# A change to a kernel

A Trainium2 kernel in Tile. Each change is traced through the code before it is run; then its result is given, and at the end why.

## The inputs

From the reference program:

~~~python
D_MODEL = 1024
BATCH = 1
SEQ = 512
DEPTH = 2
DEC_BATCH = 8
DEC_SEQ = 8
PAST_LEN = 2048
PAGE_SIZE = 128
HEAD_DIM = 64
N_HEADS_A = 8
DILATED_PATTERNS = ((128, 1), (512, 4), (2048, 16))
WIN_A = 2048
N_HEADS_B = 8
N_KV_B = 2
GQA_GROUP = N_HEADS_B // N_KV_B
WIN_B = 128
BLOCK = 128
ROPE_THETA = 10000.0
D_A = N_HEADS_A * HEAD_DIM
D_BQ = N_HEADS_B * HEAD_DIM
D_BKV = N_KV_B * HEAD_DIM
D_IN_ATTN = 3 * D_A + D_BQ + 2 * D_BKV
D_ATTN_OUT = D_A + D_BQ
D_C = D_MODEL
SSM_GROUP = 16
N_SSM_GROUPS = D_C // SSM_GROUP
SSM_STATE = 64
D_FF = ((8 * D_MODEL // 3 + 255) // 256) * 256
N_ATTN_LAYERS = (DEPTH + 1) // 2
N_SSM_LAYERS = DEPTH // 2
DN_ALPHA = (2 * DEPTH) ** 0.25
DN_BETA = (8 * DEPTH) ** -0.25
FFN_RES = 0.5
LN_EPS = 1e-5
ATTN_SCALE = HEAD_DIM ** -0.5
DT_MIN = 1e-3
DT_MAX = 1e-1
kernel_name = 'hybrid_dilated_swa_s5_decode_step'
~~~

The reference program's inputs, by name, type and shape:

~~~text
x_prompt: float32 [1, 512, 1024]
x_sample: float32 [8, 8, 1024]
cache_a_k: float32 [1, 8, 2048, 8, 64]
cache_a_v: float32 [1, 8, 2048, 8, 64]
cache_b_k: float32 [1, 8, 128, 2, 64]
cache_b_v: float32 [1, 8, 128, 2, 64]
state_c_re: float32 [1, 8, 64, 64]
state_c_im: float32 [1, 8, 64, 64]
ln_g: float32 [2, 3, 1024]
ln_b: float32 [2, 3, 1024]
ffn_w_gate: float32 [2, 2, 1024, 2816]
ffn_w_up: float32 [2, 2, 1024, 2816]
ffn_w_down: float32 [2, 2, 2816, 1024]
attn_w_in: float32 [1, 1024, 2304]
attn_sinks: float32 [1, 8]
attn_w_out: float32 [1, 1024, 1024]
ssm_w_in: float32 [1, 1024, 1024]
ssm_lambda_re: float32 [1, 64, 64]
ssm_lambda_im: float32 [1, 64, 64]
ssm_log_dt: float32 [1, 64]
ssm_b_re: float32 [1, 64, 64, 16]
ssm_b_im: float32 [1, 64, 64, 16]
ssm_c_re: float32 [1, 64, 16, 64]
ssm_c_im: float32 [1, 64, 16, 64]
ssm_d: float32 [1, 1024]
ssm_w_glu: float32 [1, 1024, 1024]
ssm_b_glu: float32 [1, 1024]
ssm_w_out: float32 [1, 1024, 1024]
~~~

## The kernel

This version passes the check below. Parts that the changes do not touch are left out, as marked.

~~~python
import math
from collections import deque
from contextlib import ExitStack
import numpy as np
import concourse.bass as bass
import concourse.tile as tile
from concourse import mybir
from concourse._compat import with_exitstack
F32 = mybir.dt.float32
F32R = mybir.dt.float32r
I32 = mybir.dt.int32
AF = mybir.ActivationFunctionType
OP = mybir.AluOpType
AX = mybir.AxisListType
PSUM = bass.MemoryType.PSUM
D = 1024
NK = 8
PARTS = (6, 8, 8)
TOK = 576
# ... lines 20 to 25 left out
ALPHA = 4.0 ** 0.25
# ... lines 27 to 37 left out
class Weights:
    def __init__(self, tc, raw_pool, nraw):
# ... lines 40 to 44 left out
        self.units = []
# ... lines 46 to 50 left out
    def slots(self, n):
        self.target = n
        self.try_close()
        while len(self.pools) < n:
            i = len(self.pools)
            cm = self.tc.tile_pool(name=f"w{i}", bufs=1, side="right", reuse_waits="tile")
            self.pools.append((cm, cm.__enter__()))
            self.free.append((i, self.clock - 9))
# ... lines 59 to 65 left out
    def add(self, units):
        self.units.extend(units)
        return units
    def dma(self):
        while self.i_dma < len(self.units) and self.i_dma - self.i_split < self.nraw:
            u = self.units[self.i_dma]
# ... lines 72 to 79 left out
    def split(self):
        u = self.units[self.i_split]
# ... lines 82 to 88 left out
        self.nc.scalar.copy(u.h[:, w], u.raw[:, w])
        self.nc.vector.tensor_tensor(u.l[:, w], u.raw[:, w], u.h[:, w].bitcast(F32), op=OP.subtract)
# ... lines 91 to 102 left out
    def used(self, u):
        u.uses -= 1
        if not u.uses:
            self.free.append((u.slot, self.clock))
            self.try_close()
class Track:
    def __init__(self):
# ... lines 110 to 113 left out
        self.wait = 0
    def add(self, gens, width=1, gap=1, whole=False):
        self.phases.append((deque(gens), width, gap, whole))
    def busy(self):
        return bool(self.live or self.todo or self.phases)
    def step(self):
        self.wait -= 1
# ... lines 121 to 124 left out
        if self.todo and len(self.live) < self.width and self.wait <= 0:
            g = self.todo.popleft()
            self.live.append(g)
            self.go(g)
            self.wait = self.gap
# ... lines 130 to 134 left out
def k_rows(ap2, k0, nk, c0, nc_):
    return ap2[k0 * 128:(k0 + nk) * 128, c0:c0 + nc_].rearrange("(k p) c -> p k c", p=128)
def build(ctx, tc, a, upto=99):
    nc = tc.nc
    ctx.enter_context(tc.manual_schedule())
    cst = ctx.enter_context(tc.tile_pool(name="cst", bufs=1))
    rawp = ctx.enter_context(tc.tile_pool(name="rawp", bufs=4))
# ... lines 142 to 146 left out
    def abank():
        return aux.tile([128, 512], F32, name="aux")
    W = Weights(tc, rawp, 4)
    W.slots(5)
    ident = cst.tile([128, 128], F32, name="ident")
    nc.sync.dma_start(ident, a["c_ident"])
    onesm = cst.tile([128, 128], F32, name="onesm")
    nc.vector.memset(onesm, 1.0 / D)
    ones2 = cst.tile([128, 128], F32, name="ones2")
    nc.vector.memset(ones2, 2.0 / D)
# ... lines 157 to 159 left out
    r = cst.tile([128, NK, TOK], F32, name="r")
    xh = cst.tile([128, NK, TOK], F32R, name="xh")
    xl = cst.tile([128, NK, TOK], F32R, name="xl")
    lng = cst.tile([128, 48], F32, name="lng")
    lnb = cst.tile([128, 48], F32, name="lnb")
    def whole(width, n=1024):
        return lambda raw: raw[:, :n].rearrange("p (k c) -> p k c", c=width)
    def cols(w, k0, nk, c0, uses):
        return Unit(nk * 128, [(whole(128, nk * 128), k_rows(w, k0, nk, c0, 128))], uses)
    def ffn_gu(l, s, i, uses):
        c0 = sum(PARTS[:i])
        return [W.add([cols(a[n][l, s], 0, NK, c * 128, uses) for n in ("ffn_w_gate", "ffn_w_up")])
                for c in range(c0, c0 + PARTS[i])]
    def ffn_dn(l, s, i, uses):
        return W.add([cols(a["ffn_w_down"][l, s], sum(PARTS[:i]), PARTS[i], o * 128, uses) for o in range(NK)])
    def ffn_units(l, s, uses=2):
        return [(ffn_gu(l, s, i, uses), ffn_dn(l, s, i, uses)) for i in range(len(PARTS))]
    def square_units(w, uses=2):
        return W.add([cols(w, 0, NK, c * 128, uses) for c in range(NK)])
    KINDS = (("va", 1024), ("va", 1280), ("qa", 0), ("qa", 256), ("ka", 512), ("ka", 768),
             ("kv", 2048), ("qb", 1536), ("qb", 1664))
    def in_units(uses, which=range(9)):
        w = a["attn_w_in"][0]
        us = []
        for i in which:
            kind, c0 = KINDS[i]
            pair = []
            for h in range(2):
# ... lines 188 to 192 left out
                pair.append(Unit(1024, src, uses))
            us.append((i, W.add(pair)))
        return us
    def out_units(uses):
        wo = a["attn_w_out"][0]
        us = []
        for c in range(NK):
            cs = slice(c * 128, (c + 1) * 128)
            src = [(whole(128, 512), wo[0:512, cs].rearrange("(k p) c -> p k c", p=128))]
            for kv in range(2):
                ps = slice(kv * 64, (kv + 1) * 64)
                src.append((lambda raw, ps=ps: raw[ps, 512:].rearrange("p (k c) -> p k c", c=128),
                            wo[512 + kv * 256:768 + kv * 256, cs].rearrange("(g d) c -> d g c", d=64)))
            us.append(Unit(1024, src, uses))
        return W.add(us)
    bg = deque()
    lo = [Track(), Track()]
    rate = [1, 1]
    ticks = [0]
    def lo_drain():
        while any(t.busy() for t in lo):
            for t in lo:
                t.step()
    def step_bg():
        if bg:
            try:
                next(bg[0])
            except StopIteration:
                bg.popleft()
    def drain_bg():
        while bg:
            step_bg()
    def hook():
        if bg:
            step_bg()
        else:
            ticks[0] += 1
            for t, n in zip(lo, rate):
                for _ in range(n if n >= 1 else int(ticks[0] * n % 1 < n)):
                    t.step()
    class LN:
        def __init__(self, g, idx, final=False):
            self.g, self.idx, self.final = g, idx, final
            self.n = g.stop - g.start
            self.acc = None
            self.s = None
            self.late = None
            self.first = self.early()
        def t(self, name, bufs=1):
# ... lines 242 to 258 stand in the diff
            self.flush()
            if self.acc is None:
                self.acc = sq
            else:
                self.late = sq
        def flush(self):
            if self.late is not None:
# ... lines 266 to 286 stand in the diff
            rstd = self.t("lnr")
# ... lines 288 to 309 stand in the diff
            for k in range(nk):
                nc.tensor.matmul(ps, u.h[:, ws(k)], th[:, k, g], start=k == 0, stop=False)
                nc.tensor.matmul(ps, u.l[:, ws(k)], th[:, k, g], start=False, stop=False)
            for k in range(nk):
                nc.tensor.matmul(ps, u.h[:, ws(k)], tl[:, k, g], start=False, stop=k == nk - 1)
            return
        for k in range(nk):
            nc.tensor.matmul(ps, u.h[:, ws(k)], th[:, k, g], start=k == 0, stop=False)
            nc.tensor.matmul(ps, u.h[:, ws(k)], tl[:, k, g], start=False, stop=False)
            nc.tensor.matmul(ps, u.l[:, ws(k)], th[:, k, g], start=False, stop=k == nk - 1)
    def run(order, units, th, tl, nk, evac, fresh=False):
        for c, g in order:
            u = units[c]
            W.need(u)
            ps = bank()[:, :g.stop - g.start]
            product(ps, u, th, tl, nk, g, fresh)
            W.used(u)
            W.pump()
            evac(ps, c, g)
            hook()
    def turns(lo_, hi, first=None):
        first = lo_ if first is None else first
        return ([(c, g) for g in (GA, GB) for c in range(lo_, first)] +
                [(c, g) for c in range(first, hi) for g in (GA, GB)])
    def warm_sqrt():
        nc.scalar.activation(warm, eps, AF.Sqrt)
    def ln_evac(evac, lns):
        def ev(ps, c, g):
            ln = lns[g.start]
            if c == 4:
                for _ in ln.first:
                    pass
# ... lines 342 to 348 stand in the diff
        run(turns(0, 4), units, th, tl, nk, ev)
        drain_bg()
        bg.append(la.first)
        bg.append(lb.first)
        step_bg()
        run([(c, GA) for c in range(4, 8)], units, th, tl, nk, ev)
        drain_bg()
        bg.append(la.finish(1))
# ... lines 357 to 365 stand in the diff
        run([(c, g) for c in range(4)], units, th, tl, nk, ev)
        drain_bg()
        bg.append(ln.first)
# ... lines 369 to 375 stand in the diff
    def ev_add(ps, c, g):
        nc.vector.tensor_tensor(r[:, c, g], r[:, c, g], ps, op=OP.add)
    def gu_run(order, gu, hh, hl, fresh=False, off=0):
        for c, g in order:
            n = g.stop - g.start
            pg = bank()[:, :n]
            pu = bank()[:, :n]
            for u, ps in zip(gu[c], (pg, pu)):
                W.need(u)
                product(ps, u, xh, xl, NK, g, fresh)
                W.used(u)
                W.pump()
                if ps is pg:
                    sg = wk.tile([128, HALF], F32, name="sg")[:, :n]
                    nc.scalar.activation(sg, pg, AF.Silu)
                    hook()
            hf = wk.tile([128, HALF], F32, name="hf")[:, :n]
            nc.vector.tensor_tensor(hf, sg, pu, op=OP.mult)
            t = slice(g.start - off, g.stop - off)
# ... lines 395 to 401 stand in the diff
            W.slots(nslots)
            for i, (gu, dn) in enumerate(units):
                nh = PARTS[i]
                if i == 0:
                    gu_run([(c, GA) for c in range(ahead)], gu, hh, hl, True)
                    gu_run([(c, GB) for c in range(ahead)], gu, hh, hl, True)
                    if side:
                        lo[0].add([side()])
                    gu_run(turns(ahead, nh), gu, hh, hl)
                    drain_bg()
                    W.slots(during)
                else:
                    gu_run(turns(0, nh), gu, hh, hl)
                if i + 1 < len(PARTS):
                    run(turns(0, 8), dn, hh, hl, nh, ev_half)
# ... lines 417 to 424 stand in the diff
            hl = hp.tile([128, max(PARTS), n], F32R, name="hl")
            sl = slice(0, n)
            for i, (gu, dn) in enumerate(units):
                nh = PARTS[i]
                gu_run([(c, g) for c in range(nh)], gu, hh, hl, i == 0, g.start)
                if i + 1 < len(PARTS):
                    run_local(dn, hh, hl, nh, g, ev_half, range(8))
                else:
                    if before_last:
                        before_last()
                    ln = LN(g, lnidx)
                    ev = ln_evac(ev_half, {g.start: ln})
                    warm_sqrt()
                    run_local(dn, hh, hl, nh, g, ev, range(4))
                    drain_bg()
                    bg.append(ln.first)
# ... lines 441 to 447 stand in the diff
        for c in chunks:
            u = units[c]
            W.need(u)
            ps = bank()[:, :n]
            product(ps, u, hh, hl, nk, slice(0, n))
            W.used(u)
            W.pump()
            evac(ps, c, g)
            hook()
    cp = [0]
    def copy(dst, src):
        cp[0] ^= 1
        if cp[0]:
            nc.scalar.copy(dst, src)
        else:
            nc.vector.tensor_copy(dst, src)
# ... lines 464 to 468 left out
    def load_x():
        with tc.tile_pool(name="xin", bufs=5, side="right") as xin:
            lnrows = xin.tile([48, 2, 128], F32, name="lnrows", bufs=1)
            xt = []
            for i, (t0, n, p0) in enumerate(TILES):
                t = xin.tile([128, D], F32, name="xt")
                nc.sync.dma_start(t[:n], rows_of(i, xs, xp))
                xt.append(t)
                if i == 1:
                    W.dma()
            nc.sync.dma_start(lnrows[:, 0], a["ln_g"].rearrange("l s (k p) -> (l s k) p", p=128))
            nc.sync.dma_start(lnrows[:, 1], a["ln_b"].rearrange("l s (k p) -> (l s k) p", p=128))
            for i, (t0, n, p0) in enumerate(TILES):
                for h in range(2):
# ... lines 483 to 485 left out
                    pv = ps.rearrange("p (k n) -> p k n", k=4)[:, :, :n]
                    ks, ts = slice(4 * h, 4 * h + 4), slice(t0, t0 + n)
                    nc.scalar.copy(xh[:, ks, ts], pv)
                    nc.vector.tensor_tensor(xl[:, ks, ts], pv, xh[:, ks, ts].bitcast(F32), op=OP.subtract)
                    nc.vector.tensor_scalar(r[:, ks, ts], pv, ALPHA, None, op0=OP.mult)
# ... lines 491 to 494 left out
            ps = abank()
            for j, t in ((0, lng), (1, lnb)):
                nc.tensor.transpose(ps[:, j * 64:j * 64 + 48], lnrows[:, j], ident[:48, :48])
                nc.vector.tensor_copy(t, ps[:, j * 64:j * 64 + 48])
    def write_y():
        with tc.tile_pool(name="yout", bufs=3) as yp:
            for i, (t0, n, p0) in enumerate(TILES):
                y = yp.tile([128, D], F32, name="yt")
                for h in range(2):
# ... lines 504 to 506 left out
                    copy(y[:n, h * 512:(h + 1) * 512], ps[:n])
                dst = rows_of(i, a["y_sample"].rearrange("b l d -> (b l) d"), a["y_prompt"][0])
                nc.sync.dma_start(dst, y[:n])
    def put_o(ps, c, t):
        nc.scalar.copy(xh[:, c, t], ps)
        nc.vector.tensor_tensor(xl[:, c, t], ps, xh[:, c, t].bitcast(F32), op=OP.subtract)
    def attention(in_a, in_b, out_a, out_b, ffn_a):
# ... lines 514 to 544 left out
        rp = st_k.enter_context(tc.tile_pool(name="rp", bufs=2, side="right", reuse_waits="tile"))
# ... lines 546 to 550 left out
        def rope(ps, n, i, nh, swap=False):
            w = nh * 64
# ... lines 553 to 555 left out
            cb = cos[:n, i].unsqueeze(1).to_broadcast([n, nh, 64])
# ... lines 557 to 559 left out
            for t in range(2):
                sb = sin[:n, i, t * 32:(t + 1) * 32].unsqueeze(1).to_broadcast([n, nh, 32])
# ... lines 562 to 569 left out
        def turn(src, n, dst, scale):
# ... lines 571 to 573 left out
            nc.scalar.activation(dst, ps[:, :len(src) * 128].rearrange("p (j t) -> p j t", t=128)[:, :, :n], AF.Copy, scale=scale)
        def in_job(pair, i, fresh):
            t0, n, p0 = TILES[i]
            ps = bank()[:n, :256]
            for u in pair:
                W.need(u)
            mms = []
            for k in range(NK):
                u, ws = pair[k // 4], slice(k % 4 * 256, (k % 4 + 1) * 256)
                x, y = xh[:, k, t0:t0 + n], xl[:, k, t0:t0 + n]
# ... lines 584 to 588 left out
            for u in pair:
                W.used(u)
            return ps
        def in_post(ui, i, ps):
# ... lines 593 to 603 left out
            if kind == "va":
                dst = v_s[:, cs] if smp else v[:, p, cs]
                nc.scalar.copy(dst, ps)
                nc.gpsimd.dma_start(flat("new_a_v")[:, cs], dst)
                return
            if kind == "kv":
                dst = vb_s if smp else vb[:, p]
                nc.scalar.copy(dst, ps[:, 128:])
# ... lines 612 to 615 left out
                d = kb_s.unsqueeze(1) if smp else kbT[:, tt].unsqueeze(1)
                pend.append(lambda: turn([rot], n, d, 1.0))
# ... lines 618 to 624 left out
            elif kind == "ka":
# ... lines 626 to 628 left out
            pend.append(lambda: turn([rot[:, 0:128], rot[:, 128:256]], n, d, 1.0 if kind == "ka" else 0.125))
            if kind == "qa" and smp:
                nc.gpsimd.dma_start(d_q[:, cs], rot)
        def in_run(units, tiles, fresh=0):
            for m, (ui, pair) in enumerate(units):
                for i in tiles:
# ... lines 635 to 637 left out
                    W.pump()
# ... lines 639 to 647 left out
        def softmax(s, n, w):
            m = sm.tile([128, 2], F32, name="st", bufs=8)
            den = sm.tile([128, 2], F32, name="st", bufs=8)
            nc.vector.tensor_reduce(m, s[:, :, :n], axis=AX.X, op=OP.max)
            nc.vector.tensor_scalar(m, m, -1.0, None, op0=OP.mult)
            for h in range(2):
                nc.scalar.activation(s[:, h, :n], s[:, h, :n], AF.Exp, bias=m[:, h:h + 1], accum_out=den[:, h:h + 1])
            nc.vector.reciprocal(den, den)
            for h in range(2):
                nc.scalar.activation(s[:, h, :w], s[:, h, :w], AF.Identity, scale=den[:, h:h + 1])
        def turn_p(s, nj):
            pt = sm.tile([128, 4, 2, 128], F32, name="pt")
            for j in range(0, nj, 2):
# ... lines 661 to 666 left out
                copy(pt[:, j:j + jn].rearrange("p j h q -> p (j h q)"), ps[:, :jn * 256])
# ... lines 668 to 718 left out
        def far_keys():
            todo = [(l, t) for l in range(8) for t in range(6)]
            ks, qs = deque(), deque()
            def load(i):
                if i < len(todo):
                    l, t = todo[i]
                    if t == 0:
                        qb = kp.tile([128, 512], F32, name="qb", bufs=2)
                        nc.sync.dma_start(qb, d_q.rearrange("(b l) c -> b l c", l=8)[:, l].unsqueeze(1).to_broadcast([8, 16, 512]))
                        qs.append(qb)
                    kc = kp.tile([128, 512], F32, name="kc")
                    nc.sync.dma_start(kc, far_rows(a["cache_a_k"], t, l, 1))
                    ks.append(kc)
            load(0)
            load(1)
            yield
            for i, (l, t) in enumerate(todo):
                if t == 0:
                    q = qs.popleft()
                load(i + 2)
                kc = ks.popleft()
                nc.vector.tensor_tensor(kc, kc, q, op=OP.mult)
                nc.vector.tensor_reduce(s_o[:, t, :, l], kc.rearrange("p (h d) -> p h d", d=64), axis=AX.X, op=OP.add)
                yield
        def sample_b(sa):
# ... lines 744 to 756 left out
            for b in range(0, 8, 4):
# ... lines 758 to 760 left out
                copy(kt[:, b:b + 4].rearrange("p b k -> p (b k)"), ps)
# ... lines 762 to 765 left out
            for b0 in (0, 3, 6):
# ... lines 767 to 772 left out
                nc.vector.tensor_tensor(s[:, b0:b0 + nb, :136], ps[:64, :nb * 136].rearrange("p (b k) -> p b k", k=136),
                                        bias_sb.unsqueeze(1).to_broadcast([64, nb, 136]), op=OP.add)
            nc.vector.tensor_copy(s[:, :, 136:137].rearrange("p b o -> p (b o)"), sinkr.to_broadcast([64, 8]))
            m = sa.tile([64, 8], F32, name="bm", bufs=1)
            den = sa.tile([64, 8], F32, name="bden", bufs=1)
            nc.vector.tensor_reduce(m, s, axis=AX.X, op=OP.max)
            nc.vector.tensor_tensor(s, s, m.unsqueeze(2).to_broadcast([64, 8, 137]), op=OP.subtract)
            nc.scalar.activation(s, s, AF.Exp)
            nc.vector.tensor_reduce(den, s, axis=AX.X, op=OP.add)
            nc.vector.reciprocal(den, den)
            nc.vector.tensor_tensor(s, s, den.unsqueeze(2).to_broadcast([64, 8, 137]), op=OP.mult)
# ... lines 784 to 789 left out
            copy(pt.rearrange("p b m -> p (b m)"), ps)
# ... lines 791 to 796 left out
            nc.vector.tensor_tensor(pb, ps.unsqueeze(1).to_broadcast([64, 8, 64]), mask[:64, 8:].unsqueeze(2).to_broadcast([64, 8, 64]), op=OP.mult)
# ... lines 798 to 802 left out
            pv = ps.rearrange("p (b g l) -> p g b l", b=8, l=8)
            for kv in range(2):
                rw = slice(kv * 64, (kv + 1) * 64)
                for g in range(4):
                    o = pv[rw, kv * 4 + g]
                    hi = xh[rw, 4 + g, SMP].rearrange("p (b l) -> p b l", l=8)
                    lo_ = xl[rw, 4 + g, SMP].rearrange("p (b l) -> p b l", l=8)
                    nc.scalar.copy(hi, o)
                    nc.vector.tensor_tensor(lo_, o, hi.bitcast(F32), op=OP.subtract)
        def sample_tasks(sa):
            ot = abank().rearrange("p (j b m) -> p j b m", j=4, b=8)
# ... lines 814 to 826 left out
            def far_scores():
                for t in range(0, 6, 3):
# ... lines 829 to 831 left out
                    nc.scalar.activation(so[:, t:t + 3].rearrange("p t b k -> p (t b k)"), ps[:64, :384], AF.Copy, scale=0.125)
            def near(b):
                kw, bk = kws.pop(b), blks[b % 2]
                kts = []
                for t in range(4):
# ... lines 837 to 840 left out
                    copy(kt.rearrange("p j k -> p (j k)"), ps)
                    kts.append(kt)
# ... lines 843 to 863 left out
                nc.vector.tensor_reduce(m, s, axis=AX.X, op=OP.max)
                nc.vector.tensor_scalar(m, m, -1.0, None, op0=OP.mult)
                nc.scalar.activation(s, s, AF.Exp, bias=m, accum_out=den)
                nc.vector.reciprocal(den, den)
                nc.scalar.activation(s[:, :512], s[:, :512], AF.Identity, scale=den)
# ... lines 869 to 879 left out
                copy(pt.rearrange("p t m -> p (t m)"), ps[:, :256])
# ... lines 881 to 896 left out
            def spread(pof, t):
                pb = sa.tile([128, 8, 64], F32, name="pb", tag="kt", bufs=4)
                nc.gpsimd.tensor_tensor(pb, pof[:, t * 64:(t + 1) * 64].unsqueeze(1).to_broadcast([128, 8, 64]),
                                        mask[:, :8].unsqueeze(2).to_broadcast([128, 8, 64]), op=OP.mult)
                return pb
            def far_values():
# ... lines 903 to 905 left out
                nc.vector.tensor_tensor(pnb, ps.unsqueeze(1).to_broadcast([64, 8, 64]), mask[:64, 8:].unsqueeze(2).to_broadcast([64, 8, 64]), op=OP.mult)
# ... lines 907 to 910 left out
                nc.scalar.copy(pof, pob[:, :384])
                pb = spread(pof, 0)
# ... lines 913 to 919 left out
                for t in range(6):
                    pv = pb.rearrange("p b (h l) -> p b h l", l=8)
                    if t < 5:
                        pb = spread(pof, t + 1)
                    for l2 in range(4):
                        i = t * 4 + l2
                        vc = far.pop(i)
                        for l in (2 * l2, 2 * l2 + 1):
                            for j in range(4):
                                nc.tensor.matmul(ot[:, j].rearrange("p b (h l) -> p b h l", l=8)[:, :, :, l],
                                                 vc[:, l - 2 * l2, j * 128:(j + 1) * 128], pv[:, :, 2 * j:2 * j + 2, l],
# ... lines 931 to 937 left out
                for h in range(2):
                    rw = slice(h * 64, (h + 1) * 64)
                    o = ot[rw, :, :, h * 8:(h + 1) * 8]
                    hi = xh[rw, 0:4, SMP].rearrange("p j (b l) -> p j b l", l=8)
                    lo_ = xl[rw, 0:4, SMP].rearrange("p j (b l) -> p j b l", l=8)
                    nc.scalar.copy(hi, o)
                    nc.vector.tensor_tensor(lo_, o, hi.bitcast(F32), op=OP.subtract)
# ... lines 945 to 951 left out
        def samples(*sts):
            while lo[1].busy():
# ... lines 954 to 958 left out
            lo[0].add(n, 5, 2)
            lo[0].add(f, 1, 1, True)
# ... lines 961 to 963 left out
        left = [16]
# ... lines 965 to 967 left out
        lo[0].add([counted(g) for p in (0, 1) for g in prompt_tasks(prompt_a, p) + prompt_tasks(prompt_b, p)], 4)
        in_run(in_b[:2], (2, 3, 4))
        in_flush()
        lo[1].add([far_keys()])
        in_run(in_b[2:8], (2, 3, 4))
        while left[0]:
            lo[0].step()
        st_q.close()
        end_group(GA, out_a, xh, xl, NK, ev_add, 1, wait=2)
# ... lines 977 to 980 left out
        lo[0].add([g for f in (prompt_a, prompt_b) for p in (2, 3) for g in prompt_tasks(f, p)], 4)
        lo[0].add([samples(st_f, st_m, st_p)], 1, 1, True)
        def out_b_now():
            lo_drain()
            st_s.close()
            end_group(GB, out_b, xh, xl, NK, ev_add, 1, wait=1)
        ffn_group(ffn_a, GA, 2, out_b_now, wait=1)
    dram = ctx.enter_context(tc.tile_pool(name="dr", bufs=1, space=bass.MemoryType.DRAM))
    d_q = dram.tile([64, 512], F32, name="d_q")
    d_e = dram.tile([8, 128, 1024], F32, name="d_e")
    d_f = dram.tile([8, 128, 1024], F32, name="d_f")
    d_t = dram.tile([8, 128, 1024], F32, name="d_t")
    d_w = dram.tile([8, 128, 1024], F32, name="d_w")
# ... lines 994 to 996 left out
    def ssm_pre():
        st = ExitStack()
        pre = st.enter_context(tc.tile_pool(name="pre", bufs=1, side="right", reuse_waits="tile"))
# ... lines 1000 to 1004 left out
        def ts(o, x, s1, s2=None, op0=OP.mult, op1=None):
# ... lines 1006 to 1026 left out
        ps = bank()
# ... lines 1028 to 1034 left out
        def exp(o, v):
            w = y
            ts(w, v, 88.0, -87.0, OP.min, OP.max)
            ts(k, w, 1.0 / math.log(2.0), magic, OP.mult, OP.add)
            ts(k, k, -magic, op0=OP.add)
# ... lines 1040 to 1042 left out
            ts(k, k, 127.0, 2.0 ** 23, OP.add, OP.mult)
            V.tensor_copy(e2, k)
            ts(o, w, 1.0 / math.factorial(8))
# ... lines 1046 to 1055 left out
        ts(k, y, 1.0 / (2 * math.pi), magic, OP.mult, OP.add)
        ts(k, k, -magic, op0=OP.add)
# ... lines 1058 to 1063 left out
        ts(y, y, top, -top, OP.min, OP.max)
        co, si = t64("co"), t64("si")
        nc.scalar.activation(si, y, AF.Sin)
        ts(x, y, -1.0)
        tt(x, x, y, OP.max)
        nc.scalar.activation(co, x, AF.Sin, scale=-1.0, bias=half_pi)
# ... lines 1070 to 1072 left out
        def cmul(orr, oi, ar, ai, br, bi, shape):
# ... lines 1074 to 1077 left out
            tt(u2, ai, bi, OP.mult)
            tt(v1, u1, u2, OP.subtract)
            tt(u1, ar, bi, OP.mult)
# ... lines 1081 to 1088 left out
        u3 = lambda t: t.unsqueeze(2)
# ... lines 1090 to 1093 left out
        b2 = lambda t, i, n: e(t, i).to_broadcast([128, 64, n])
# ... lines 1095 to 1107 left out
        for j in range(8):
# ... lines 1109 to 1114 left out
            ts(x, x, -0.5, 1.5, OP.mult, OP.add)
# ... lines 1116 to 1122 left out
        V.reciprocal(x, x)
        nr = k
        ts(u3(nr), e(pr, 1), -1.0, op0=OP.add)
# ... lines 1126 to 1132 left out
        tt(fi, fi, y, OP.subtract)
# ... lines 1134 to 1137 left out
        def load(ch):
            gs = slice(ch * 8, ch * 8 + 8)
            bx = pre.tile([128, 8, 16], F32, name="bx", bufs=2)
            by = pre.tile([128, 8, 16], F32, name="by", bufs=2)
            cin = pre.tile([128, 2, 2, 64], F32, name="cin", bufs=2)
            dsk = pre.tile([16, 8, 16], F32, name="dsk", bufs=2)
            br, bi, cre, cim = (a[n][0, gs] for n in ("ssm_b_re", "ssm_b_im", "ssm_c_re", "ssm_c_im"))
            for t, top_, bot in ((bx, br, bi), (by, bi, br)):
                q.dma_start(t[:64], top_.rearrange("g p n -> p g n"))
                q.dma_start(t[64:], bot.rearrange("g p n -> p g n"))
            for i, j, src in ((0, 0, cre), (0, 1, cim), (1, 0, cim), (1, 1, cre)):
                q.dma_start(cin[:, i, j], src.rearrange("g n p -> (g n) p"))
            dd = a["ssm_d"]
            q.dma_start(dsk.rearrange("p g n -> p (g n)"), bass.AP(tensor=dd.tensor, offset=dd.offset + ch * 128, ap=[[0, 16], [1, 128]]))
            return bx, by, cin, dsk
        nxt = load(0)
        yield
        for ch in range(8):
            gs = slice(ch * 8, ch * 8 + 8)
            bx, by, cin, dsk = nxt
            if ch < 7:
                nxt = load(ch + 1)
# ... lines 1160 to 1162 left out
            ts(by[:64], by[:64], -1.0)
# ... lines 1164 to 1166 left out
            nc.scalar.activation(cw.rearrange("p g n -> p (g n)"), ps[:, 128:256], AF.Copy, scale=-1.0)
# ... lines 1168 to 1171 left out
            frb = fr[:, gs].unsqueeze(2).to_broadcast([128, 8, 16])
            fib = fi[:, gs].unsqueeze(2).to_broadcast([128, 8, 16])
# ... lines 1174 to 1178 left out
            tt(b2_, b2_, bt, OP.subtract)
# ... lines 1180 to 1182 left out
            pk = lambda p, k0: p[:, gs, k0:k0 + 8].unsqueeze(3).to_broadcast([128] + big)
            bb = lambda t: t.unsqueeze(2).to_broadcast([128] + big)
# ... lines 1185 to 1194 left out
            q.dma_start(d_f[ch], out.rearrange("p g m -> p (g m)"))
            yield
            out = pre.tile([128, 8, 128], F32, name="out", bufs=2)
            for h in range(2):
# ... lines 1199 to 1201 left out
                nc.scalar.copy(out[:, 4 * h:4 * h + 4].rearrange("p g m -> p (g m)"), ps)
            q.dma_start(d_e[ch], out.rearrange("p g m -> p (g m)"))
# ... lines 1204 to 1207 left out
            pv = ps[:, :128].rearrange("p (g n) -> p g n", n=16)
            nc.scalar.copy(t7[:, ch], pv)
            tt(dsk, dsk, ident[:16, :16].unsqueeze(1).to_broadcast([16, 8, 16]), OP.mult)
            tt(t7[:16, ch], t7[:16, ch], dsk, OP.add)
# ... lines 1212 to 1216 left out
            for j in range(6):
# ... lines 1218 to 1220 left out
                wrb = wr[:, gs, j:j + 1].to_broadcast([128, 8, n])
                wib = wi[:, gs, j:j + 1].to_broadcast([128, 8, n])
# ... lines 1223 to 1225 left out
                tt(tw[:, 0, :, n:2 * n], u1, u2, OP.subtract)
# ... lines 1227 to 1232 left out
            q.dma_start(d_w[ch], tw.rearrange("p x g c -> p (x g c)"))
            yield
        for t in range(8):
            r0 = 16 * (7 - t)
            dst = d_t.rearrange("c p (t j) -> t p c j", t=8)[t]
            q.dma_start(dst[r0:], t7[:128 - r0].rearrange("p c g n -> p c (g n)"))
            if r0:
                q.dma_start(dst[:r0], zero[:r0].unsqueeze(1).to_broadcast([r0, 8, 128]))
# ... lines 1241 to 1243 left out
    def ssm_stage(w_in, w_glu, w_out):
        st = ExitStack()
        sp = st.enter_context(tc.tile_pool(name="sp", bufs=1, reuse_waits="tile"))
        u = sp.tile([128, NK, TOK], F32, name="u")
        bglu = sp.tile([128, 8], F32, name="bglu")
        st_w = ExitStack()
        sw = st_w.enter_context(tc.tile_pool(name="sw", bufs=2, side="right", reuse_waits="tile"))
        gb = sw.tile([8, 128], F32, name="gb", bufs=1)
        nc.gpsimd.dma_start(gb, a["ssm_b_glu"][0].rearrange("(k p) -> k p", p=128))
        h0 = sw.tile([128, 8, 64], F32, name="h0", bufs=1)
        h0x = sw.tile([128, 8, 64], F32, name="h0x", bufs=1)
        hfin = sw.tile([128, 8, 64], F32, name="hfin", bufs=1)
        hpr = sw.tile([128, 64], F32, name="hpr", bufs=1)
        srows = []
        for od in (("re", "im"), ("im", "re")):
            rows = sw.tile([128, 4, 2, 64], F32, name="ut", bufs=1) if not srows else sw.tile([128, 4, 2, 64], F32, name="y", bufs=1)
            for i, n in enumerate(od):
# ... lines 1261 to 1273 stand in the diff
                for t in range(4):
                    nc.tensor.transpose(ps[:, t * 128:(t + 1) * 128], rows[:, t].rearrange("p x y -> p (x y)"), ident)
                copy(x.rearrange("p b g -> p (b g)"), ps)
            ps = abank()
            nc.tensor.transpose(ps[:, :8], gb, ident[:8, :8])
            nc.vector.tensor_copy(bglu, ps[:, :8])
            return
# ... lines 1281 to 1287 stand in the diff
            for h in range(2):
# ... lines 1289 to 1295 stand in the diff
            for h in range(2):
# ... lines 1297 to 1303 stand in the diff
            for h in range(2):
                ps = bank()
                for i in range(4):
                    g = 4 * h + i
                    nc.tensor.matmul(ps[:, i * 72:(i + 1) * 72], E[:, g * 128:(g + 1) * 128], ug[:, g], start=True, stop=True)
# ... lines 1309 to 1315 stand in the diff
            t1 = sw.tile([128, 8, 8], F32, name="t1")
            t2 = sw.tile([128, 8, 8], F32, name="t2")
            nc.gpsimd.tensor_tensor(t1, hb(h0), ab_(a8r), op=OP.mult)
            nc.gpsimd.tensor_tensor(t2, hb(h0x), ab_(a8s), op=OP.mult)
            nc.gpsimd.tensor_tensor(t1, t1, t2, op=OP.add)
            nc.gpsimd.tensor_tensor(hb(hfin), t1, gd[:, :, 32:40], op=OP.add)
            mb = sw.tile([128, 8, 64], F32, name="mb", bufs=1)
            nc.gpsimd.tensor_copy(mb, mag8[:, gs].unsqueeze(2).to_broadcast([128, 8, 64]))
            nc.gpsimd.memset(mb[:, :, 0:1], 0.0)
            prm = lambda t: t.rearrange("p g (b c) -> p (g b) c", c=40)[:, :, 0:32]
            tw = lambda i: TW[:, i * 512:(i + 1) * 512].rearrange("p (x c) -> p x c", c=32)
            gp, xp_ = prm(gd), prm(gx)
            nc.vector.tensor_tensor(gp, gp, tw(0), op=OP.mult)
            nc.vector.tensor_tensor(xp_, xp_, tw(1), op=OP.mult)
            rot = sw.tile([128, 512], F32, name="rot", bufs=1)
            nc.vector.tensor_tensor(rot.rearrange("p (x c) -> p x c", c=32), gp, xp_, op=OP.add)
            s1 = sw.tile([128, 512], F32, name="s1", bufs=1)
            nc.vector.tensor_tensor_scan(s1, mb.rearrange("p g c -> p (g c)"), rot, 0.0, op0=OP.mult, op1=OP.add)
            nc.scalar.copy(rot[:64], s1[64:])
            nc.vector.tensor_copy(rot[64:], s1[:64])
            hin = sw.tile([128, 8, 73], F32, name="hin")
            nc.gpsimd.tensor_copy(hin[:, :, 32:40], hb(h0))
            nc.gpsimd.memset(hin[:, :, 0:1], 0.0)
            nc.vector.tensor_tensor(s1, s1, TW[:, :512], op=OP.mult)
            nc.vector.tensor_tensor(rot, rot, TW[:, 512:], op=OP.mult)
            s1v, s2v = (t.rearrange("p (g c) -> p g c", g=8) for t in (s1, rot))
            nc.vector.tensor_tensor(hin[:, :, 1:32], s1v[:, :, 0:31], s2v[:, :, 0:31], op=OP.subtract)
            nc.vector.tensor_tensor(hin[:, :, 40:73], s1v[:, :, 31:], s2v[:, :, 31:], op=OP.subtract)
# ... lines 1344 to 1349 stand in the diff
                for i in range(4):
                    g = 4 * h + i
# ... lines 1352 to 1362 stand in the diff
                for i in range(4):
                    nc.tensor.transpose(ps[:, i * 72:(i + 1) * 72], yt[:, 4 * h + i].rearrange("c g n -> c (g n)"), ident[:72, :72])
                nc.scalar.activation(yv[:, 4 * h:4 * h + 4], ps[:, :288].rearrange("p (t c) -> p t c", t=4), AF.Gelu_apprx_tanh)
            yield
            if late is None:
                pair(ch)
            else:
                late.append(ch)
        def pair(ch):
# ... lines 1372 to 1388 stand in the diff
        late = None
        lo_drain()
        rate[0] = 1
        for hf, (src, n) in ((hfin, (None, 4)),):
            fin = sw.tile([128, 4, 128], F32, name="y", bufs=1)
            ps = bank()
            for t in range(4):
                nc.tensor.transpose(ps[:, t * 128:(t + 1) * 128], hfin[:, 2 * t:2 * t + 2].rearrange("p b g -> p (b g)"), ident)
            nc.vector.tensor_copy(fin.rearrange("p t m -> p (t m)"), ps)
            for i, n in enumerate(("re", "im")):
                nc.gpsimd.dma_start(a[f"new_c_{n}_sample"][0].rearrange("(t b) g p -> (b g) t p", b=2), fin[:, :, i * 64:(i + 1) * 64])
        fin = sw.tile([64, 128], F32, name="ut", bufs=1)
        ps = bank()
# ... lines 1402 to 1406 left out
        with tc.tile_pool(name="zp", bufs=1, reuse_waits="tile") as zp:
            zh = zp.tile([128, NK, TOK], F32R, name="zh")
            zl = zp.tile([128, NK, TOK], F32R, name="zl")
            W.slots(7)
            def ev_z(ps, c, g):
                n = g.stop - g.start
                sg = wk.tile([128, HALF], F32, name="sg")[:, :n]
                nc.scalar.activation(sg, ps, AF.Sigmoid, bias=bglu[:, c:c + 1])
                zf = wk.tile([128, HALF], F32, name="hf")[:, :n]
                nc.vector.tensor_tensor(zf, sg, u[:, c, g], op=OP.mult)
                nc.scalar.copy(zh[:, c, g], zf)
                nc.vector.tensor_tensor(zl[:, c, g], zf, zh[:, c, g].bitcast(F32), op=OP.subtract)
            run(turns(0, 8), w_glu, xh, xl, NK, ev_z)
            end_stage(w_out, zh, zl, NK, ev_add, 4)
        st.close()
    def stop():
        drain_bg()
        lo_drain()
        for c in range(NK):
            nc.vector.tensor_scalar(r[:, c], r[:, c], 1.0 / ALPHA, None, op0=OP.mult)
        W.slots(0)
        write_y()
    ffn00 = ffn_units(0, 0)
    if upto > 1:
# ... lines 1431 to 1435 left out
        for i in range(3):
# ... lines 1437 to 1439 left out
            ffn_a.append((gu, ffn_dn(0, 1, i, 1)))
# ... lines 1441 to 1449 left out
    bg.append(x)
    ffn_joint(ffn00, 0, ahead=2, nslots=5, during=5, after=4, side=ssm_pre)
# ... lines 1452 to 1454 left out
    W.slots(8)
    ffn_group(ffn_b, GB, 2, wait=4)
    if upto == 3:
        return stop()
    ffn_joint(ffn10, 3, wait=2, after=4)
# ... lines 1460 to 1462 left out
    W.slots(8)
    if upto == 5:
        return stop()
    ffn_joint(ffn11, 5, True)
    drain_bg()
    W.slots(0)
# ... lines 1469 to 1526 left out
~~~

## The check

Each version is built for the chip and then run in the instruction-level simulator with its race detector on. The run must end, and the outputs must be finite and agree with the reference within bounds. A version can fail by a data race, a semaphore race, a deadlock, NaN or inf, wrong values, a read of memory that it has not written, or a refusal by the build. The simulator fills memory that was never written with NaN and refuses most reads of bytes that still belong to an earlier tile. Tile gives a tile its slot at its first write; tiles of one tag take their slots in the order in which the code first writes them, while other ready work may be reordered; a deadlock over slots is found when the kernel is built.

## Change 1, to the kernel above

~~~diff
--- before.py
+++ after.py
@@ -242,17 +242,14 @@
             name += "A" if self.g is GA else "B"
             return wk.tile([128, self.n], F32, name=name, bufs=bufs)
         def early(self):
-            s = self.t("lns")
-            nc.vector.tensor_reduce(s, r[:, 0:4, self.g].rearrange("p k n -> p n k"), axis=AX.X, op=OP.add)
             yield
             m = abank()[:, :self.n]
-            nc.tensor.matmul(m, ones2, s, start=True, stop=True)
+            nc.tensor.matmul(m, ones2, self.s, start=True, stop=True)
             for c in range(0, NK, 2):
                 nc.vector.tensor_tensor(r[:, c:c + 2, self.g], r[:, c:c + 2, self.g],
                                         m.unsqueeze(1).to_broadcast([128, 2, self.n]), op=OP.subtract)
             for c in range(4):
                 self.square(c)
-            self.s = self.t("lns")
         def square(self, c):
             sq = self.t("lnsq", 2) if self.acc is not None else self.t("lnacc")
             nc.scalar.activation(sq, r[:, c, self.g], AF.Square)
@@ -266,21 +263,23 @@
                 nc.vector.tensor_tensor(self.acc, self.acc, self.late, op=OP.add)
             self.late = None
         def chunk(self, c):
-            if c < 4:
-                return
             x = r[:, c, self.g]
-            if c == 5:
-                nc.vector.tensor_tensor(self.s, r[:, 4, self.g], x, op=OP.add)
-            elif c > 5:
+            if c % 4 == 1:
+                self.s = self.t("lns")
+                nc.vector.tensor_tensor(self.s, r[:, c - 1, self.g], x, op=OP.add)
+            elif c % 4:
                 nc.vector.tensor_tensor(self.s, self.s, x, op=OP.add)
-            self.square(c)
-        def finish(self, wait):
+            if c >= 4:
+                self.square(c)
+        def finish(self, wait, spread=False):
             g, n = self.g, self.n
             self.flush()
             for _ in range(wait):
                 yield
-            mu = abank()[:, :n]
-            nc.tensor.matmul(mu, onesm, self.s, start=True, stop=True)
+            mu = self.t("lns")
+            ps = abank()
+            nc.tensor.matmul(ps[:, :n], onesm, self.s, start=True, stop=True)
+            nc.scalar.copy(mu, ps[:, :n])
             e2 = abank()[:, :n]
             nc.tensor.matmul(e2, onesm, self.acc, start=True, stop=True)
             var = self.t("lnsq", 2)
@@ -288,22 +287,30 @@
             nc.scalar.activation(var, mu, AF.Square)
             nc.vector.tensor_tensor(var, e2, var, op=OP.subtract)
             nc.scalar.activation(rstd, var, AF.Sqrt, bias=eps)
-            for c in range(0, NK, 2):
-                nc.vector.tensor_tensor(r[:, c:c + 2, g], r[:, c:c + 2, g],
-                                        mu.unsqueeze(1).to_broadcast([128, 2, n]), op=OP.subtract)
-                if c == 2:
-                    nc.vector.reciprocal(rstd, rstd)
-            gi = lambda c: lng[:, self.idx * NK + c:self.idx * NK + c + 1]
-            bi = lambda c: lnb[:, self.idx * NK + c:self.idx * NK + c + 1]
-            for c in range(NK):
-                nc.vector.scalar_tensor_tensor(r[:, c, g], r[:, c, g], gi(c), rstd, op0=OP.mult, op1=OP.mult)
-                o = r if self.final else xh
-                nc.scalar.activation(o[:, c, g], r[:, c, g], AF.Identity, bias=bi(c))
-            if not self.final:
-                for c in range(NK):
-                    nc.vector.scalar_tensor_tensor(xl[:, c, g], r[:, c, g], bi(c), xh[:, c, g].bitcast(F32),
-                                                   op0=OP.add, op1=OP.subtract)
-                    nc.gpsimd.tensor_scalar(r[:, c, g], r[:, c, g], bi(c), ALPHA, op0=OP.add, op1=OP.mult)
+            nc.vector.reciprocal(rstd, rstd)
+            def norm(c):
+                two = r[:, c:c + 2, g]
+                for x, op in ((mu, OP.subtract), (rstd, OP.mult)):
+                    nc.vector.tensor_tensor(two, two, x.unsqueeze(1).to_broadcast([128, 2, n]), op=op)
+                for i in (c, c + 1):
+                    k = self.idx * NK + i
+                    nc.scalar.activation(r[:, i, g], r[:, i, g], AF.Identity, scale=lng[:, k:k + 1], bias=lnb[:, k:k + 1])
+                    if not self.final:
+                        nc.scalar.copy(xh[:, i, g], r[:, i, g])
+            def low(c):
+                two = r[:, c:c + 2, g]
+                if not self.final:
+                    nc.vector.tensor_tensor(xl[:, c:c + 2, g], two, xh[:, c:c + 2, g].bitcast(F32), op=OP.subtract)
+                    nc.gpsimd.tensor_scalar(two, two, ALPHA, None, op0=OP.mult)
+            if spread:
+                for c in range(0, NK, 2):
+                    norm(c)
+                    low(c)
+                    yield
+            else:
+                for f in (norm, low):
+                    for c in range(0, NK, 2):
+                        f(c)
     def product(ps, u, th, tl, nk, g, fresh=False):
         ws = lambda k: slice(k * 128, (k + 1) * 128)
         if fresh:
@@ -342,7 +349,7 @@
             evac(ps, c, g)
             ln.chunk(c)
         return ev
-    def end_stage(units, th, tl, nk, evac, lnidx, final=False, wait=4):
+    def end_stage(units, th, tl, nk, evac, lnidx, final=False, wait=4, spread=False):
         la, lb = LN(GA, lnidx, final), LN(GB, lnidx, final)
         ev = ln_evac(evac, {GA.start: la, GB.start: lb})
         warm_sqrt()
@@ -357,9 +364,9 @@
         step_bg()
         run([(c, GB) for c in range(4, 8)], units, th, tl, nk, ev)
         drain_bg()
-        bg.append(lb.finish(wait))
+        bg.append(lb.finish(wait, spread))
         step_bg()
-    def end_group(g, units, th, tl, nk, evac, lnidx, wait=1):
+    def end_group(g, units, th, tl, nk, evac, lnidx, wait=1, spread=False):
         ln = LN(g, lnidx)
         ev = ln_evac(evac, {g.start: ln})
         warm_sqrt()
@@ -369,7 +376,7 @@
         step_bg()
         run([(c, g) for c in range(4, 8)], units, th, tl, nk, ev)
         drain_bg()
-        bg.append(ln.finish(wait))
+        bg.append(ln.finish(wait, spread))
         step_bg()
     def ev_half(ps, c, g):
         nc.vector.scalar_tensor_tensor(r[:, c, g], ps, 0.5, r[:, c, g], op0=OP.mult, op1=OP.add)
@@ -395,7 +402,7 @@
             nc.scalar.copy(hh[:, c, t], hf)
             nc.vector.tensor_tensor(hl[:, c, t], hf, hh[:, c, t].bitcast(F32), op=OP.subtract)
             hook()
-    def ffn_joint(units, lnidx, final=False, ahead=3, wait=4, nslots=8, during=8, after=8, side=None):
+    def ffn_joint(units, lnidx, final=False, ahead=3, wait=4, nslots=8, during=8, after=8, side=None, spread=False):
         with tc.tile_pool(name="hp", bufs=1, reuse_waits="tile") as hp:
             hh = hp.tile([128, max(PARTS), TOK], F32R, name="hh")
             hl = hp.tile([128, max(PARTS), TOK], F32R, name="hl")
@@ -417,8 +424,8 @@
                 else:
                     lo_drain()
                     W.slots(after)
-                    end_stage(dn, hh, hl, nh, ev_half, lnidx, final, wait)
-    def ffn_group(units, g, lnidx, before_last=None, wait=1):
+                    end_stage(dn, hh, hl, nh, ev_half, lnidx, final, wait, spread)
+    def ffn_group(units, g, lnidx, before_last=None, wait=1, spread=False):
         n = g.stop - g.start
         with tc.tile_pool(name="hp", bufs=1, side="right", reuse_waits="tile") as hp:
             hh = hp.tile([128, max(PARTS), n], F32R, name="hh")
@@ -441,7 +448,7 @@
                     step_bg()
                     run_local(dn, hh, hl, nh, g, ev, range(4, 8))
                     drain_bg()
-                    bg.append(ln.finish(wait))
+                    bg.append(ln.finish(wait, spread))
                     step_bg()
     def run_local(units, hh, hl, nk, g, evac, chunks):
         n = g.stop - g.start
@@ -1261,13 +1268,11 @@
                 nc.sync.dma_start(rows[:, :, i], a["state_c_" + n][0].rearrange("(t b) g p -> (b g) t p", b=2))
             srows.append(rows)
         mats = {}
-        def load(ch):
-            ts = []
-            for n, d in (("E", d_e), ("W", d_w), ("T", d_t), ("F", d_f)):
+        def load(n, ch):
+            if ch < 8:
                 t = sw.tile([128, 1024], F32, name="m" + n)
-                nc.sync.dma_start(t, d[ch])
-                ts.append(t)
-            mats[ch] = ts
+                nc.sync.dma_start(t, {"E": d_e, "W": d_w, "T": d_t, "F": d_f}[n][ch])
+                mats[n, ch] = t
         def first():
             for x, rows in zip((h0, h0x), srows):
                 ps = bank()
@@ -1281,7 +1286,7 @@
             yield
         def ssm_chunk(ch):
             yield
-            E, TW, T, F = mats[ch]
+            E, TW = mats["E", ch], mats["W", ch]
             gs = slice(ch * 8, ch * 8 + 8)
             uv = u[:, ch].rearrange("p (c t) -> p t c", t=8)
             ut = sw.tile([72, 8, 8, 16], F32, name="ut", bufs=1)
@@ -1289,7 +1294,7 @@
                 ps = bank()
                 for i in range(4):
                     nc.tensor.transpose(ps[:72, i * 128:(i + 1) * 128], uv[:, 7 - (4 * h + i)], ident)
-                copy(ut[:, :, 4 * h:4 * h + 4].rearrange("c g s n -> c s g n"),
+                nc.scalar.copy(ut[:, :, 4 * h:4 * h + 4].rearrange("c g s n -> c s g n"),
                      ps[:72].rearrange("c (s g n) -> c s g n", g=8, n=16))
             yield
             ug = sw.tile([128, 8, 72], F32, name="ug")
@@ -1297,7 +1302,7 @@
                 ps = bank()
                 for i in range(4):
                     nc.tensor.transpose(ps[:, i * 72:(i + 1) * 72], ut[:, 4 * h + i].rearrange("c s n -> c (s n)"), ident[:72, :72])
-                copy(ug[:, 4 * h:4 * h + 4].rearrange("p g c -> p (g c)"), ps[:, :288])
+                nc.scalar.copy(ug[:, 4 * h:4 * h + 4].rearrange("p g c -> p (g c)"), ps[:, :288])
             yield
             gd = sw.tile([128, 8, 80], F32, name="gd", bufs=1)
             gx = sw.tile([128, 8, 80], F32, name="gx", bufs=1)
@@ -1309,7 +1314,7 @@
                 hs = slice(4 * h, 4 * h + 4)
                 pv = ps[:, :288].rearrange("p (g c) -> p g c", g=4)
                 nc.scalar.copy(gd[:, hs, :72], pv)
-                nc.vector.tensor_copy(gx[:64, hs, :72], pv[64:])
+                copy(gx[:64, hs, :72], pv[64:])
                 nc.scalar.copy(gx[64:, hs, :72], pv[:64])
             hb = lambda t: t[:, :, gs].rearrange("p b g -> p g b")
             ab_ = lambda t: t[:, gs].unsqueeze(2).to_broadcast([128, 8, 8])
@@ -1344,6 +1349,10 @@
             nc.gpsimd.tensor_copy(hpr[:, gs].unsqueeze(2), hin[:, :, 72:73])
             yield
             yield
+            load("E", ch + 2)
+            load("W", ch + 2)
+            yield
+            T, F = mats["T", ch], mats["F", ch]
             yt = sw.tile([72, 8, 8, 16], F32, name="y", bufs=1)
             for h in range(2):
                 ps = bank()
@@ -1352,11 +1361,11 @@
                     o = ps[:72, i * 128:(i + 1) * 128]
                     nc.tensor.matmul(o, ug[:, g], T.rearrange("p (t g n) -> p g t n", t=8, g=8)[:, g], start=True, stop=False)
                     nc.tensor.matmul(o, hin[:, g, 0:72], F[:, g * 128:(g + 1) * 128], start=False, stop=True)
-                copy(yt[:, :, 4 * h:4 * h + 4].rearrange("c t g n -> c g t n"),
+                nc.scalar.copy(yt[:, :, 4 * h:4 * h + 4].rearrange("c t g n -> c g t n"),
                      ps[:72].rearrange("c (g t n) -> c g t n", g=4, n=16))
-            if ch + 2 < 8:
-                load(ch + 2)
-            yield
+            yield
+            load("T", ch + 2)
+            load("F", ch + 2)
             yv = u[:, ch].rearrange("p (c t) -> p t c", t=8)
             for h in range(2):
                 ps = bank()
@@ -1372,17 +1381,18 @@
             nc.scalar.copy(xh[:, ch], u[:, ch])
             nc.vector.tensor_tensor(xl[:, ch], u[:, ch], xh[:, ch].bitcast(F32), op=OP.subtract)
         late = []
-        load(0)
-        load(1)
+        for ch in range(2):
+            for n in "EWTF":
+                load(n, ch)
         lo[0].add([first()])
         def ev_u(ps, c, g):
             nc.scalar.copy(u[:, c, g], ps)
             if g is GB:
-                lo[0].add([ssm_chunk(c)], 3, 3)
+                lo[0].add([ssm_chunk(c)], 4, 2)
         order = turns(0, 8, 3)
         run(order[:3], w_in, xh, xl, NK, ev_u, True)
         drain_bg()
-        rate[0] = 2
+        rate[0] = 1
         run(order[3:], w_in, xh, xl, NK, ev_u)
         for ch in late:
             pair(ch)
~~~

### Trace

1. Hunks in order.
- `early`: the reduce goes; the matmul now reads `self.s`; the late `lns` allocation goes.
- `chunk`: `lns` is allocated at c=1 and c=5; `square` stays at c>=4.
- `finish`: `mu` becomes a third `lns` tile copied out of a bank of `abank()`; scaling and bias are regrouped into `norm` and `low`; `spread` is added.
- `end_stage`, `end_group`, `ffn_joint`, `ffn_group`: pass `spread` through, default False.
- SSM: `load(n, ch)` handles one matrix, with `mats` keyed by pair; E/W and T/F are fetched at different stages, with one more yield; some `copy` become `nc.scalar.copy`, and one vector copy becomes `copy`; tracks go from 3,3 to 4,2; `rate[0]` is 1.

2. Is `self.s` written before `early` reads it? c=0: 0 % 4 is 0, nothing. c=1 allocates and writes r0+r1; c=2 and c=3 add. `end_stage` runs `turns(0, 4)` for both groups before either `first` is appended, and the first `step_bg()` stops at the bare yield. Another hook, or `for _ in ln.first` at c=4, then issues the matmul. The sum is over chunks 0 to 3, as the reduce gave. c=4 only squares; c=5 allocates anew with r4+r5, then 6 and 7 add. After the subtraction of 2/D times the first half's sum, chunks 0 to 3 sum to zero, so `onesm` times r4..r7 is the remaining mean. `run_local` in `ffn_group` uses the same c order.

3. Can three `lns` tiles in one buffer lock? First s: last reader is the matmul in `early`, issued by c=4, before c=5 writes the second. Second s: last reader is the `onesm` matmul, issued before `nc.scalar.copy(mu, ps[:, :n])` writes the third. That copy depends on the matmul anyway. The third, `mu`, is read until the last `norm`. The next LN of the same group writes `lns` at its c=1, earlier than the old code did. Is the previous `finish` issued by then? Without spread it emits everything after at most four waits.
   - `ffn_joint` with ahead=3 gives two hooks per gate/up item, so six in its GA items alone, and `drain_bg()` follows the first part.
   - The SSM calls `drain_bg()` after `order[:3]`.
   - `attention` calls `drain_bg()` before each `end_group`, and A and B have separate tags. GA's next LN comes only at the last part of `ffn_group`, after many hooks.
   - `la.finish(1)` is drained before `lb.finish` is appended.
   Every slot wait therefore points to instructions already issued.

4. Values in `finish`. `two` is [128,2,n]; `mu` and `rstd` broadcast over axis 1. `rstd` receives Sqrt, then the reciprocal, before `norm`. ACT computes func(scale*in+bias), so the in-place Identity gives r*g+b. Index k reaches 5*8+7=47 of 48 columns. `xh` is the rounded copy; `low` writes xl = r - xh, then GpSimd multiplies r by ALPHA in place. The old form gave xl = r*g+b-xh and r = (r*g+b)*ALPHA: equal apart from rounding order. With `final`, r ends as r*g+b, as before. GpSimd touches only SBUF; `var` takes one PSUM operand, `e2`. Per the Trainium skill's PSUM page two PSUM tensor inputs to VectorE would be wrong; there is only one here. The GpSimd rewrite of r follows DVE's read and ACT's read, both tracked tile accesses.

5. `spread`: no printed call passes True, so the else branch runs: four `norm`, then four `low`. Left-out calls cannot have the name, since it is new and they are unchanged.

6. SSM stages, counting resumptions of chunk ch begun at tick t: t to the first yield; t+1 reads E, TW and writes `ut`; t+2 `ug`; t+3 gd through `hpr`; t+4 empty; t+5 loads E and W for ch+2; t+6 reads T, F and writes `yt`; t+7 loads T, F and does the Gelu; t+8 `pair` or `late`.

7. Does `mats["E", ch]` exist? Chunks 0 and 1 are preloaded. `wait = gap` with gap 2 starts chunk 2 no earlier than t+4 relative to chunk 0. It takes E at t+5, the very tick on which chunk 0 loads it. This is a tie. The lines of `Track.step` which resume live generators are left out. The printed part appends to the end of `live`; oldest-first resumption places chunk 0's load first. A later start only loosens it. T/F: chunk 2 takes them at t+10, loaded at t+7. Middle trip: chunk 5's E is loaded by chunk 3 in the same relation. Last: chunks 6 and 7 call with 8 and 9, and `if ch < 8` skips.

8. Do buffers survive the shorter gap?
- `ug`, two buffers: chunk 0 reads it last at t+6 (the T matmul); chunk 2 writes at t+4+2=t+6. A tie again, resolved oldest first.
- `hin`, two buffers: last read t+6, chunk 2 writes at t+7.
- `ut`, one: written t+1, read t+2; chunk 1 writes at t+3.
- `y`, one: written t+6, read t+7; chunk 1 writes at t+8.
- `gd`, `gx`, `mb`, `rot`, `s1`: written and read inside one resumption.
- `mE`, `mW`: last read t+3, replaced from t+5. `mT`, `mF`: last read t+6, replaced at t+7.
Width 4 only delays a start, which helps. A DMA waiting for a slot on the sync queue waits for PE or DVE work already issued, so no cycle forms.

9. Is `u` or `xh` disturbed? Chunk c is added after its GB evacuation, and GA for c comes earlier in `turns(0, 8, 3)`. The Gelu writes only `u[:, ch]` after its transposes. `xh` is rewritten by `pair`, held in `late` until the w_in run is issued; afterwards `late = None` and `lo_drain()` finishes the rest. A lower rate leaves more chunks to that drain, none lost. `first()` runs as the earlier phase, so the shared `ut` and `y` row tiles are read before chunk 0 writes those tags.

10. Engine changes: ACT reads PSUM and writes SBUF in the permuted copies; the previous alternating `copy` already put such patterns there. `copy(gx[:64], pv[64:])` moves from partition 64 to 0 on ACT or DVE; the neighbouring line does the mirror on ACT. `bank()` tiles are consumed in the resumption that fills them. No tile grows.

11. Weighing: no printed line yields a fault. The riskiest access is chunk ch+2's `mats["E", ch]` and its `ug` write, which coincide with chunk ch's tick; `load("E", ch + 2)`, placed after exactly five yields, closes the former under oldest-first stepping. The remaining doubt is the unseen part of `Track.step`. The version is expected to pass.

Verdict before the run: it passes the check (chance of passing: 85 in 100).

### Result

The version passed the check.

## Why change 1 passed

A near version was refused by the build:

~~~text
ValueError: Not enough space for pool "pre" with 42.8125 kb per partition, max_allocated=0 in MemoryType.SB. There was 40.65625 kb per partition left
  Pool allocated at kernel.py:1006
  line 1534, in kernel: build_kernel(tc, a)
~~~

From that version to this one:

~~~diff
--- before.py
+++ after.py
@@ -277,5 +277,5 @@
             for _ in range(wait):
                 yield
-            mu = self.t("lnm")
+            mu = self.t("lns")
             ps = abank()
             nc.tensor.matmul(ps[:, :n], onesm, self.s, start=True, stop=True)
~~~

The easiest place to break was where `mu` lives. Before the change it was a PSUM tile of `abank()`; now it is copied to SBUF. `mu = self.t("lns")` puts it in the slot already used for the sums, so that pool gets no new tag.

The near version wrote `mu = self.t("lnm")`. `t` appends A or B, so that adds two one-buffer tiles of `self.n` fp32 values. If the two groups split the 576 tokens, as the printed code suggests, that is 576 × 4 = 2304 bytes, or 2.25 KiB per partition. The message says "pre" needed 42.8125 and had 40.65625: short by 2.15625. Giving 2.25 back leaves 42.90625, inferred to clear the need by 0.09375 KiB (96 bytes). The space rule comes from the message; sharing of slots by tag is how the pools work.

Sharing is safe by the code. The `onesm` matmul on `self.s` is the last reader of the second sum, and it is issued before `nc.scalar.copy(mu, ps[:, :n])`, which depends on it through `ps`. The first sum is read in `early`, issued by c=4, before c=5 writes the second. So these two slot waits point back to work already issued. The third, on `mu` itself, is the next LN's first write to the tag in the same group; step 3 argues that the previous `finish` has been issued by then.

On a chip. No chip run of this version is shown, and a pass in the simulator leaves that open.

The trace in hindsight. The forecast was right. Step 3 decided it for the slot: it followed the three `lns` tiles and closed the wait. It did not say why the tag is shared; no step weighed the SBUF cost of a separate tag, though step 10's "No tile grows" agrees with the reuse.

Steps 7 and 8 rested on left-out lines of `Track.step`, taking oldest-first resumption for the ties on `mats["E", ch]` and `ug`; step 9 likewise assumed phase order for `first()`. The pass shows that those ties did no harm in this build, without showing the unseen order.

To carry over. When a change moves a value from PSUM into an SBUF tile, check both the bytes a new tag would take from pools opened later and, if a one-buffer tag is reused, that the old tile's last reader is issued before the new first write.
